# A change to a kernel

A Trainium2 kernel in Tile. Each change is traced through the code before it is run; then its result is given, and at the end why.

## The inputs

From the reference program:

~~~python
D_MODEL = 2048
BATCH = 1
SEQ = 256
DEPTH = 1
CHUNK = 64
QUERY_BLOCK = 128
SB_HEADS = 8
SB_HEAD_DIM = 128
MLA_HEADS = 8
MLA_NOPE_DIM = 128
MLA_ROPE_DIM = 64
MLA_V_DIM = 128
MLA_Q_RANK = 768
MLA_KV_RANK = 512
N_BRANCHES = 2
D_FF = -(-8 * D_MODEL // (3 * 256)) * 256
ROPE_THETA = 10000.0
NORM_EPS = 1e-6
NEG_INF = -1e30
SB_WIDTH = SB_HEADS * SB_HEAD_DIM
MLA_QK_DIM = MLA_NOPE_DIM + MLA_ROPE_DIM
IN_WIDTHS = [SB_WIDTH, SB_WIDTH, SB_WIDTH, MLA_Q_RANK, MLA_KV_RANK, MLA_ROPE_DIM, N_BRANCHES * D_MODEL]
D_IN = int(sum(IN_WIDTHS))
IN_OFFSETS = [int(o) for o in np.cumsum(IN_WIDTHS)[:-1]]
kernel_name = "sandwich_gated_stickbreaking_mla_swiglu"
_drawn_inputs = setup_inputs
def setup_inputs(seed: int = 0) -> dict:
    key = jax.random.key(seed)
    ks = jax.random.split(key, 20)
    f32 = jnp.float32
    def w(k, shape, fan_in):
        return jax.random.normal(k, shape, f32) * fan_in ** -0.5
    def gain(k, dim):
        return 1.0 + 0.1 * jax.random.normal(k, (DEPTH, dim), f32)
    x = jax.random.normal(ks[0], (BATCH, SEQ, D_MODEL), f32)
    offsets = jax.random.randint(ks[1], (BATCH, 1), 0, 4096) * CHUNK
    positions = (offsets + jnp.arange(SEQ, dtype=jnp.int32)[None, :]).astype(jnp.int32)
    return {
        "x": x,
        "positions": positions,
        "norm_pre_mix": gain(ks[2], D_MODEL),
        "w_in": w(ks[3], (DEPTH, D_MODEL, D_IN), D_MODEL),
        "b_gate": 0.1 * jax.random.normal(ks[4], (DEPTH, N_BRANCHES * D_MODEL), f32),
        "q_norm": gain(ks[5], MLA_Q_RANK),
        "w_uq": w(ks[6], (DEPTH, MLA_Q_RANK, MLA_HEADS * MLA_QK_DIM), MLA_Q_RANK),
        "kv_norm": gain(ks[7], MLA_KV_RANK),
        "w_ukv": w(ks[8], (DEPTH, MLA_KV_RANK, MLA_HEADS * (MLA_NOPE_DIM + MLA_V_DIM)), MLA_KV_RANK),
        "w_o_sb": w(ks[9], (DEPTH, SB_WIDTH, D_MODEL), SB_WIDTH),
        "w_o_mla": w(ks[10], (DEPTH, MLA_HEADS * MLA_V_DIM, D_MODEL), MLA_HEADS * MLA_V_DIM),
        "w_out": w(ks[11], (DEPTH, D_MODEL, D_MODEL), D_MODEL),
        "norm_post_mix": gain(ks[12], D_MODEL),
        "norm_pre_ffn": gain(ks[13], D_MODEL),
        "w_gate_up": w(ks[14], (DEPTH, D_MODEL, 2 * D_FF), D_MODEL),
        "w_down": w(ks[15], (DEPTH, D_FF, D_MODEL), D_FF),
        "norm_post_ffn": gain(ks[16], D_MODEL),
    }
def setup_inputs(seed=0):
    import zlib
    import numpy as np
    out = dict(_drawn_inputs(seed))
    spreads = {}
    factors = {'q_norm': 3.112}
    for name, (base, spread) in spreads.items():
        noise = np.random.default_rng([zlib.crc32(name.encode()), seed]).standard_normal(out[name].shape)
        drawn = base * np.exp(spread * noise) if base else spread * noise
        out[name] = __import__('jax').numpy.asarray(drawn.astype(out[name].dtype))
    for name, factor in factors.items():
        out[name] = (out[name] * factor).astype(out[name].dtype)
    return out
~~~

## The kernel

This version passes the check below. Parts that the changes do not touch are left out, as marked.

~~~python
import math
from contextlib import ExitStack
import numpy as np
import concourse.bass as bass
import concourse.tile as tile
from concourse import mybir
from concourse.masks import make_identity
from concourse._compat import with_exitstack
F32 = mybir.dt.float32
F32R = mybir.dt.float32r
I32 = mybir.dt.int32
AF = mybir.ActivationFunctionType
ALU = mybir.AluOpType
AX = mybir.AxisListType
P = 128
D = 2048
T = 256
NH = 8
KD = D // P
FF = 5632
KF = FF // P
EPS = 1e-6
COLS = (("norm_pre_mix", KD), ("q_norm", 6), ("kv_norm", 4), ("b_gate", 32), ("norm_pre_ffn", KD), ("inv_freq", 1))
NEG = -1e30
MAGIC = 1.5 * 2.0 ** 23
LIM = 0.49999997
LATE = 4
TURN = 7
GP = (1,)
HOLD = 1
SB_SCALE = 128 ** -0.5
MLA_SCALE = 192 ** -0.5
TWO_PI = 2.0 * math.pi
INV_2PI_BITS = 0x28BE60DB9391054A7F09D5F47D4D377036D8A5664F10E4107F9458EAF7AEF1586DC91B8E909374B8
INV_2PI_LEN = 320
def inv_two_pi_chunks(n):
    out, pos = [], 2
    for j in range(n):
        chunk = (INV_2PI_BITS >> (INV_2PI_LEN - pos - 12)) & 0xFFF
        out.append(float(chunk) * 2.0 ** -(pos + 12))
        pos += 12
    return out
@with_exitstack
def block_kernel(ctx: ExitStack, tc: tile.TileContext, a: dict, out: bass.AP):
    nc = tc.nc
    V, S, G, TE = nc.vector, nc.scalar, nc.gpsimd, nc.tensor
    const = ctx.enter_context(tc.tile_pool(name="const", bufs=1))
    big = ctx.enter_context(tc.tile_pool(name="big", bufs=1))
    wp = ctx.enter_context(tc.tile_pool(name="wp", bufs=3))
    sl = ctx.enter_context(tc.tile_pool(name="sl", bufs=52))
    tmp = ctx.enter_context(tc.tile_pool(name="tmp", bufs=2))
    pmm = ctx.enter_context(tc.tile_pool(name="pmm", bufs=2, space=bass.MemoryType.PSUM))
    pat = ctx.enter_context(tc.tile_pool(name="pat", bufs=4, space=bass.MemoryType.PSUM))
    def slot(name, dt=F32):
        return sl.tile([P, 2, T], dt, tag="slot", name=name)
    def at_bank(name):
        return pat.tile([P, 512], F32, tag="at", name=name)
    def mm_pair(name):
        return pmm.tile([P, 2, 512], F32, tag="mm", name=name)
    S.preload_act_table_set("sqrt_and_others")
    packed = const.tile([P, sum(n for _, n in COLS)], F32, tag="packed", name="packed")
    nc.sync.dma_start(packed, a["columns"])
    cols, at = {}, 0
    for name, n in COLS:
        cols[name] = packed[:, at:at + n]
        at += n
    gpre = cols["norm_pre_mix"]
    ones = const.tile([P, P], F32, tag="ones", name="ones")
    V.memset(ones, 1.0)
    streams, split_ins = {}, [None, None]
    def unit(stream, cols_n, cuts=1, eng=None, first=None):
        off = streams.get(stream, 0)
        streams[stream] = off + P * cols_n
        src = a[stream][off:off + P * cols_n].rearrange("(p c) -> p c", p=P)
        raw = wp.tile([P, 1024], F32, tag="raw", name=f"raw_{stream}_{off}", bufs=4)
        hi = wp.tile([P, 1024], F32R, tag="hi", name=f"hi_{stream}_{off}", bufs=4)
        lo = wp.tile([P, 1024], F32R, tag="lo", name=f"lo_{stream}_{off}", bufs=4)
        w = cols_n // cuts
        for c in range(cuts):
            cs = slice(c * w, c * w + w)
            if first:
                first(c)
            nc.sync.dma_start(raw[:, cs], src[:, cs])
            split_ins[0] = S.activation(hi[:, cs], raw[:, cs], AF.Copy)
            mi = (eng or V).tensor_tensor(lo[:, cs], raw[:, cs], hi[:, cs].bitcast(F32), op=ALU.subtract)
            if eng is None:
                split_ins[1] = mi
        return hi, lo
    xs = big.tile([P, KD, 2, T], F32R, tag="A", name="xs")
    xT = [None] * 8
    def load_x(k, n):
        if k % 2 == 0:
            xT[k // 2] = slot(f"xT{k // 2}")
        x_t = xT[k // 2]
        i = k % 2
        nc.sync.dma_start(x_t[:, i:i + n], a["xT"][:, k:k + n, :])
        for i in range(i, i + n):
            S.activation(xs[:, k, 0], x_t[:, i], AF.Copy, scale=gpre[:, k:k + 1])
            V.scalar_tensor_tensor(xs[:, k, 1], x_t[:, i], gpre[:, k:k + 1], xs[:, k, 0].bitcast(F32),
                                   op0=ALU.mult, op1=ALU.subtract)
            k += 1
    def rsqrt(r, v):
        t = slot("newton").rearrange("p a b -> p (a b)")[:, :r.free_size()]
        S.activation(r, v, AF.Sqrt)
        V.reciprocal(r, r)
        V.tensor_tensor(t, r, r, op=ALU.mult)
        V.tensor_tensor(t, t, v, op=ALU.mult)
        V.tensor_scalar(t, t, -0.5, 1.5, op0=ALU.mult, op1=ALU.add)
        V.tensor_tensor(r, r, t, op=ALU.mult)
    def row_sums(acc, name):
        ps = at_bank(f"{name}_row")
        TE.matmul(ps[:, :T], lhsT=ones, rhs=acc, start=True, stop=True)
        return ps[:, :T]
    def col_sums(acc, name):
        ps = at_bank(f"{name}_col")
        for t in range(2):
            TE.matmul(ps[:, t:t + 1], lhsT=acc[:, t * P:(t + 1) * P], rhs=ones[:, 0:1], start=t == 0, stop=True,
                      skip_group_check=True)
        return ps[:, 0:2]
    hooks, count = {}, [0]
    def at_unit(u, *fns):
        hooks.setdefault(u, []).extend(fns)
    def unit_done(mm):
        u = count[0]
        count[0] += 1
        with tc.issue_after(mm.ins), tc.issue_after(split_ins[0].ins), tc.issue_after(split_ins[1].ins):
            for fn in hooks.pop(u, ()):
                fn()
    def pair(name, stream, K, per, rhs, first=None, eng=None, middle=None, after=None):
        ps = mm_pair(f"{name}_ps")
        for u in range(K // per):
            cuts = (4 if u == 0 else 2) if first else 1
            with ExitStack() as order:
                if after and u >= after[0]:
                    for ins in after[1:]:
                        order.enter_context(tc.issue_after(ins))
                hi, lo = unit(stream, per * 2 * P, cuts, eng(u) if eng else None, first and (lambda c: first(u, c)))
            for i in range(per):
                k = u * per + i
                if middle and i == per // 2:
                    middle(u)
                for j in range(2):
                    o = (i * 2 + j) * P
                    r = rhs(k)
                    TE.matmul(ps[:, j, :], lhsT=hi[:, o:o + P], rhs=r, start=k == 0, stop=False,
                              skip_group_check=True)
                    mm = TE.matmul(ps[:, j, 0:T], lhsT=lo[:, o:o + P], rhs=r[:, 0], start=False, stop=k == K - 1,
                                   skip_group_check=True)
            unit_done(mm)
        return ps
    def fold(ps, row, out_t):
        tb = tmp.tile([P, 2, T], F32, tag="t2", name="tb", bufs=6)
        S.activation(tb, ps[:, :, T:], AF.Copy)
        V.tensor_tensor(out_t, ps[:, :, 0:T], tb, op=ALU.add)
        if row is not None:
            V.tensor_tensor(out_t, out_t, row[:, None, :].to_broadcast([P, 2, T]), op=ALU.mult)
    def token(name, stream, K, lhs, done=None):
        if done:
            ps = [mm_pair(f"{name}_ps{t}")[:, 0] for t in range(2)]
        else:
            both = mm_pair(f"{name}_ps")
            ps = [both[:, t] for t in range(2)]
        n = K // 2
        late = LATE if done else 0
        order = [(u, t) for u in range(n - late) for t in range(2)]
        order += [(u, t) for t in range(2) for u in range(n - late, n)]
        w = {}
        for u, t in order:
            if u not in w:
                w[u] = unit(stream, 1024)
            hi, lo = w[u]
            ts = slice(t * P, t * P + P)
            for i in range(2):
                k = u * 2 + i
                l = lhs(k)
                cs = slice(i * 512, i * 512 + 512)
                TE.matmul(ps[t], lhsT=l[:, 0, ts], rhs=hi[:, cs], start=k == 0, stop=False)
                TE.matmul(ps[t], lhsT=l[:, 1, ts], rhs=hi[:, cs], start=False, stop=False)
                mm = TE.matmul(ps[t], lhsT=l[:, 0, ts], rhs=lo[:, cs], start=False, stop=k == K - 1)
            if t == 1:
                unit_done(mm)
            if done and u == n - 1:
                done(ps[t], t)
        return ps
    xk = lambda k: xs[:, k]
    def load_first(u, c):
        if u == 0:
            load_x(c, 1)
        else:
            load_x(4 * u + 2 * c, 2)
    r0 = const.tile([P, T], F32, tag="r", name="r0")
    r0c = const.tile([P, 2], F32, tag="r0c", name="r0c")
# ... lines 193 to 195 left out
    r0c_sq = const.tile([P, 2], F32, tag="r0c_sq", name="r0c_sq")
    acc_x = []
    def x_stats():
        ssx = slot("ssx")
        for c in range(8):
            sq = ssx if c == 0 else tmp.tile([P, 2, T], F32, tag="t2", name=f"sq{c}", bufs=6)
            S.activation(sq, xT[c], AF.Square)
            if c:
                G.tensor_tensor(ssx, ssx, sq, op=ALU.add)
            yield
        acc = slot("ssx1")[:, 0]
        G.tensor_tensor(acc, ssx[:, 0], ssx[:, 1], op=ALU.add)
        acc_x.append(acc)
    def x_scale():
        acc = acc_x[0]
        v = slot("vx")[:, 0]
        V.tensor_scalar(v, row_sums(acc, "x"), 1.0 / D, EPS, op0=ALU.mult, op1=ALU.add)
        rsqrt(r0, v)
        vc = const.tile([P, 2], F32, tag="vxc", name="vxc")
        V.tensor_scalar(vc, col_sums(acc, "x"), 1.0 / D, EPS, op0=ALU.mult, op1=ALU.add)
        rsqrt(r0c, vc)
        V.tensor_tensor(r0_sq[:, 0], r0, r0, op=ALU.mult)
        V.tensor_tensor(r0c_sq, r0c, r0c, op=ALU.mult)
        V.tensor_scalar_mul(r0q, r0, SB_SCALE)
    ident = const.tile([P, P], F32, tag="ident", name="ident")
    negones = const.tile([P, P], F32, tag="negones", name="negones")
    negT = const.tile([P, P], F32, tag="negT", name="negT")
    negT_r = const.tile([P, P], F32R, tag="negT_r", name="negT_r")
    negones_r = const.tile([P, P], F32R, tag="negones_r", name="negones_r")
    perm = const.tile([P, P], F32, tag="perm", name="perm")
    mask = const.tile([P, 384], F32, tag="mask", name="mask")
    sgn = const.tile([P, 1], F32, tag="sgn", name="sgn")
# ... lines 228 to 234 left out
        G.affine_select(negT, negones, pattern=[[-1, P]], compare_op=ALU.is_ge, fill=0.0, base=0,
                        channel_multiplier=1)
# ... lines 237 to 249 left out
        V.tensor_tensor(a2, a1, ang, op=ALU.subtract)
        V.tensor_tensor(a1, a1, a2, op=ALU.subtract)
        V.tensor_tensor(a2, ang, a1, op=ALU.subtract)
        def wrap(t):
            V.tensor_scalar(pf, t, MAGIC, -MAGIC, op0=ALU.add, op1=ALU.add)
            V.tensor_tensor(t, t, pf, op=ALU.subtract)
# ... lines 256 to 260 left out
        V.tensor_tensor(turn, turn, pf, op=ALU.subtract)
# ... lines 262 to 276 left out
        S.activation(sint, turn, AF.Sin, scale=TWO_PI)
        S.activation(cost, cost, AF.Sin, scale=TWO_PI)
# ... lines 279 to 287 left out
    lat = {}
    for nm, n in (("q", 6), ("kv", 4)):
        acc = slot(f"acc_{nm}")[:, 0]
        g = cols[f"{nm}_norm"]
        for p in range(n // 2):
            first = nm == "q" and p == 0
            ps = pair(f"lat_{nm}{p}", "w_lat", KD, 4, xk, load_first if first else None)
            s = tmp.tile([P, 2, T], F32, tag="t2", name="s", bufs=6)
            fold(ps, None, s)
            sq = tmp.tile([P, 2, T], F32, tag="t2", name="sq", bufs=6)
# ... lines 298 to 310 left out
        lat[nm] = acc
    def rope_of(raw, name):
        ps = at_bank(f"{name}_sw")
        TE.matmul(ps[:, :T], lhsT=perm, rhs=raw, start=True, stop=True)
        u = tmp.tile([P, 2, T], F32, tag="t2", name="u", bufs=6)
        u1, u2 = u[:, 0], u[:, 1]
        V.tensor_tensor(u1, raw, cost, op=ALU.mult)
        V.tensor_tensor(u2, ps[:, :T], sint, op=ALU.mult)
        return u1, u2
    kps = at_bank("kr_ps")
    for u in range(2):
        hi, lo = unit("w_kr", 1024)
        for i in range(8):
            k = u * 8 + i
            TE.matmul(kps, lhsT=hi[:, i * P:i * P + P], rhs=xs[:, k], start=k == 0, stop=False, skip_group_check=True)
            mm = TE.matmul(kps[:, 0:T], lhsT=lo[:, i * P:i * P + P], rhs=xs[:, k, 0], start=False, stop=k == KD - 1,
                           skip_group_check=True)
        unit_done(mm)
    kraw = slot("kraw")[:, 0]
    def take_k():
        kb = slot("kb")[:, 0]
        S.activation(kb, kps[:, T:], AF.Copy)
        V.tensor_tensor(kraw, kps[:, 0:T], kb, op=ALU.add)
        V.tensor_tensor(kraw, kraw, r0, op=ALU.mult)
    at_unit(count[0] + 1, take_k)
    qsb, ksb, vsb = [], [], []
    def proj_q(p):
        ps = pair(f"q_sb{p}", "w_q", KD, 4, xk)
        t = slot(f"q_sb{p}")
        fold(ps, r0q, t)
        qsb.append(t)
    def proj_k(p):
        ps = pair(f"k_sb{p}", "w_k", KD, 4, xk)
        t = slot(f"k_sb{p}")
        fold(ps, r0, t)
        ksb.append(t)
    def proj_v(c):
        ps = token(f"v_sb{c}", "w_v", KD, xk)
        for t in range(2):
            v = slot(f"v_sb{c}{t}")
            V.tensor_scalar_mul(v.rearrange("p a b -> p (a b)"), ps[t], r0c[:, t:t + 1])
            vsb.append(v)
    def rope_k():
        u1, u2 = rope_of(kraw, "k")
        V.tensor_tensor(krr, u1, u2, op=ALU.add)
    at_unit(26, rope_k)
    rlat = slot("rlat")
    rq, rkv = rlat[:, 0], rlat[:, 1]
    rkvc = const.tile([P, 2], F32, tag="rkvc", name="rkvc")
    def lat_scale(r, sums, acc, r_x, r_x_sq, n, name, scale=None):
        v = slot(f"v_{name}").rearrange("p a b -> p (a b)")[:, :r.free_size()]
        V.scalar_tensor_tensor(v, sums(acc, name), 1.0 / n, r_x_sq, op0=ALU.mult, op1=ALU.mult)
        V.tensor_scalar_add(v, v, EPS)
        rsqrt(r, v)
        V.tensor_tensor(r, r, r_x, op=ALU.mult)
        if scale:
            V.tensor_scalar_mul(r, r, scale)
    at_unit(25, lambda: lat_scale(rq, row_sums, lat["q"], r0, r0_sq[:, 0], 768, "q", MLA_SCALE))
    at_unit(29, lambda: lat_scale(rkv, row_sums, lat["kv"], r0, r0_sq[:, 0], 512, "kv"))
    at_unit(32, lambda: lat_scale(rkvc, col_sums, lat["kv"], r0c, r0c_sq, 512, "kvc"))
    for p in range(4):
        proj_q(p)
    qn, kn, vm, qz = [], [], [], []
    for p in range(4):
        ps = pair(f"qn{p}", "w_uqn", 6, 3, lambda k: lat["q", k])
# ... lines 376 to 378 left out
    for p in range(4):
        z = slot(f"qz{p}")
        G.memset(z[64:128, 0], 0.0)
        G.memset(z[0:64, 1], 0.0)
        qz.append(z)
    def rope_q(p, s):
        for j in range(2):
            u1, u2 = rope_of(s[:, j], f"q{p}{j}")
            z = qz[2 * p + j]
            V.tensor_tensor(z[0:64, 0], u1[0:64], u2[0:64], op=ALU.add)
            V.tensor_tensor(z[64:128, 1], u1[64:128], u2[64:128], op=ALU.add)
    for p in range(2):
        ps = pair(f"qr{p}", "w_uqr", 6, 3, lambda k: lat["q", k])
        s = tmp.tile([P, 2, T], F32, tag="t2", name="s", bufs=6)
        fold(ps, rq, s)
        at_unit(count[0] + 1, lambda p=p, s=s: rope_q(p, s))
    for p in range(4):
        ps = pair(f"kn{p}", "w_ukn", 4, 4, lambda k: lat["kv", k])
        t = slot(f"kn{p}")
        fold(ps, rkv, t)
        kn.append(t)
    for c in range(2):
        ps = token(f"vm{c}", "w_ukv", 4, lambda k: lat["kv", k])
        for t in range(2):
            v = slot(f"vm{c}{t}")
            V.tensor_scalar_mul(v.rearrange("p a b -> p (a b)"), ps[t], rkvc[:, t:t + 1])
            vm.append(v)
    def vpart(v, h, t):
        return v[2 * (h // 4) + t].rearrange("p a b -> p (a b)")[:, (h % 4) * P:(h % 4) * P + P]
    def split_to(t, ps):
        S.activation(t[:, 0], ps, AF.Copy)
        V.tensor_tensor(t[:, 1], ps, t[:, 0].bitcast(F32), op=ALU.subtract)
    ymla, ysb = [None] * NH, [None] * NH
    part = {}
    def mla_scores(h):
        p, j = h // 2, h % 2
        q, k, z = qn[p][:, j], kn[p][:, j], qz[p][:, j]
        s = at_bank(f"s{h}")
        for l, r in ((q, k), (z, krr)):
            TE.matmul(s[:, 0:128], lhsT=l[:, 0:128], rhs=r[:, 0:128], start=r is k, stop=r is krr,
                      skip_group_check=True)
            TE.matmul(s[:, 128:384], lhsT=l[:, 128:256], rhs=r, start=False, stop=r is krr, skip_group_check=True)
        mx = tmp.tile([P, 4], F32, tag="mx", name="mx", bufs=3)
        e = slot(f"e{h}").rearrange("p a b -> p (a b)")[:, 0:384]
# ... lines 423 to 431 left out
    def mla_turn(h):
        e = part[h]
        pt = at_bank(f"pt{h}")
        for i, o in ((0, 0), (1, 128), (2, 256)):
            TE.transpose(pt[:, o:o + 128], e[:, i * 128:i * 128 + 128], ident)
        pT = slot(f"pT{h}").rearrange("p a b -> p (a b)")[:, 0:384]
        S.activation(pT, pt[:, 0:384], AF.Copy)
        part[h] = pT
    def mla_values(h):
        pT = part[h]
        y = at_bank(f"ym{h}")
        TE.matmul(y[:, 0:T], lhsT=vpart(vm, h, 0), rhs=pT[:, 0:256], start=True, stop=False, skip_group_check=True)
        TE.matmul(y[:, 128:T], lhsT=vpart(vm, h, 1), rhs=pT[:, 256:384], start=False, stop=True, skip_group_check=True)
        t = slot(f"ymla{h}", F32R)
        split_to(t, y[:, 0:T])
        ymla[h] = t
    last_exp = [None]
    def flat(t):
        return t.rearrange("p a b -> p (a b)")
    def below_diagonal(x):
        G.affine_select(x, x, pattern=[[0, 2], [1, P]], compare_op=ALU.is_gt, fill=0.0, base=0, channel_multiplier=-1)
# ... lines 453 to 521 left out
    for jj in range(16):
        ps = pair(f"gate{jj}", "w_gate", KD, 4, xk)
        t = slot(f"gate{jj}")
        fold(ps, r0, t)
        gates.append(t)
    xres = []
    for t in range(2):
        for n in range(4):
            x_t = slot(f"x{t}{n}")
            G.dma_start(x_t.rearrange("p a b -> p (a b)"), a["x"][t * P:(t + 1) * P, n * 512:(n + 1) * 512])
            xres.append(x_t)
    gpost = []
    for n in range(4):
        g_t = slot(f"gpost{n}")
        G.dma_start(g_t.rearrange("p a b -> p (a b)"),
                    a["norm_post_mix"][n * 512:(n + 1) * 512].partition_broadcast(P))
        G.tensor_scalar_mul(g_t, g_t, -1.0)
        gpost.append(g_t)
    gffn = []
    for n in range(4):
        g_t = slot(f"gffn{n}")
        G.dma_start(g_t.rearrange("p a b -> p (a b)"),
                    a["norm_pre_ffn"][n * 512:(n + 1) * 512].partition_broadcast(P))
        gffn.append(g_t)
    mixed = []
    for jj in range(16):
        gt = gates[jj]
        with tc.issue_after(last_exp[0].ins):
            for b in range(2):
                S.activation(gt[:, b], gt[:, b], AF.Sigmoid, bias=cols["b_gate"][:, 16 * b + jj:16 * b + jj + 1])
        ps = mm_pair(f"wo{jj}_ps")
        for u in range(2):
            hi, lo = unit("w_o", 1024)
            for i in range(4):
                k = u * 4 + i
                for j in range(2):
                    o = (i * 2 + j) * P
                    r = (ysb, ymla)[j][k]
                    TE.matmul(ps[:, j, :], lhsT=hi[:, o:o + P], rhs=r, start=k == 0, stop=False, skip_group_check=True)
                    mm = TE.matmul(ps[:, j, 0:T], lhsT=lo[:, o:o + P], rhs=r[:, 0], start=False, stop=k == 7,
                                   skip_group_check=True)
            unit_done(mm)
        s = tmp.tile([P, 2, T], F32, tag="t2", name="s", bufs=6)
        fold(ps, None, s)
        V.tensor_tensor(s, s, gt, op=ALU.mult)
        V.tensor_tensor(s[:, 0], s[:, 0], s[:, 1], op=ALU.add)
        m = slot(f"mixed{jj}", F32R)
# ... lines 569 to 571 left out
    ss1 = const.tile([P, 2, 4], F32, tag="ss1", name="ss1")
    ss2 = const.tile([P, 2, 4], F32, tag="ss2", name="ss2")
    mg, hres = {}, {}
    hs = big.tile([P, KD, 2, T], F32R, tag="A", name="hs")
    gf = cols["norm_pre_ffn"]
    def squares(ss, x, t, n):
        sq = tmp.tile([P, 512], F32, tag="t2", name="sqo", bufs=6)
        S.activation(sq, x, AF.Square, accum_out=ss[:, t, n:n + 1])
    ready = [None]
    def neg_rsqrt(ss, t, name, between=None):
        r, v, p, y = [const.tile([P, 1], F32, tag=f"{name}{i}{t}", name=f"{name}{i}{t}") for i in range(4)]
        V.tensor_reduce(p, ss[:, t, 0:3], axis=AX.X, op=ALU.add)
        V.tensor_scalar(p, p, 4.0 / D, 4.0 * EPS, op0=ALU.mult, op1=ALU.add)
        V.tensor_scalar(v, ss[:, t, 3:4], 4.0 / D, p, op0=ALU.mult, op1=ALU.add)
        act = S.activation(y, v, AF.Sqrt)
        if between:
            between()
        V.reciprocal(y, y)
        V.scalar_tensor_tensor(r, y, v, y, op0=ALU.mult, op1=ALU.mult)
        ready[0] = act.ins, V.scalar_tensor_tensor(r, r, 3.0, y, op0=ALU.subtract, op1=ALU.mult).ins
        return r
    def mg_part(ps, t, n):
        mg[t, n] = flat(slot(f"mg{t}{n}"))
        V.tensor_tensor(mg[t, n], ps, flat(gpost[n]), op=ALU.mult)
    r1s = [None, None]
    def after_mix(ps, t):
        squares(ss1, ps, t, 3)
        r1s[t] = neg_rsqrt(ss1, t, "r1", None if t else lambda: mg_part(ps, t, 3))
        if t == 0:
            for n in range(4):
                residual(0, n)
        else:
            tp = first_residual()
            with tc.issue_after(ready[0][1]):
                first_parts(tp)
                mg_part(ps, 1, 3)
                for n in range(1, 4):
                    turned(0, n)
    hgs = {}
    def residual(t, n):
        x_t = flat(xres[t * 4 + n])
        hres[t, n] = x_t
        V.scalar_tensor_tensor(x_t, mg[t, n], r1s[t], x_t, op0=ALU.mult, op1=ALU.add)
        hg = tmp.tile([P, 512], F32, tag="t2", name="hg", bufs=6)
        G.tensor_tensor(hg, x_t, flat(gffn[n]), op=ALU.mult)
        hgs[t, n] = hg
    def turned(t, n):
        ts = slice(t * P, t * P + P)
        tp = at_bank(f"tp{n}{t}")
        for kk in range(4):
            TE.transpose(tp[:, kk * P:kk * P + P], hgs[t, n][:, kk * P:kk * P + P], ident)
        ks = slice(4 * n, 4 * n + 4)
        tp = tp.rearrange("p (k t) -> p k t", t=P)
        S.activation(hs[:, ks, 0, ts], tp, AF.Copy)
        V.tensor_tensor(hs[:, ks, 1, ts], tp, hs[:, ks, 0, ts].bitcast(F32), op=ALU.subtract)
    def first_residual():
        x_t = flat(xres[4])
        hres[1, 0] = x_t
        tp = at_bank("tp01")
        for k in range(4):
            c = slice(k * P, k * P + P)
            h = V.scalar_tensor_tensor(x_t[:, c], mg[1, 0][:, c], r1s[1], x_t[:, c], op0=ALU.mult, op1=ALU.add)
            TE.transpose(tp[:, c], x_t[:, c], ident)
        ready[0] = ready[0][0], h.ins
        return tp
    def first_parts(tp):
        ts = slice(P, 2 * P)
        for k in range(4):
            S.activation(hs[:, k, 0, ts], tp[:, k * P:k * P + P], AF.Copy, scale=gf[:, k:k + 1])
        for k in range(4):
            V.scalar_tensor_tensor(hs[:, k, 1, ts], tp[:, k * P:k * P + P], gf[:, k:k + 1],
                                   hs[:, k, 0, ts].bitcast(F32), op0=ALU.mult, op1=ALU.subtract)
    def later_residual(u):
        if u < 3:
            residual(1, u + 1)
            turned(1, u + 1)
    at_unit(count[0] + 2, lambda: S.preload_act_table_set("sqrt_and_others"))
    for n in range(3):
        ps = token(f"wout{n}", "w_out", KD, lambda k: mixed[k])
        for t in range(2):
            squares(ss1, ps[t], t, n)
            mg_part(ps[t], t, n)
    at_unit(count[0] + TURN, lambda: turned(0, 0))
    token("wout3", "w_out", KD, lambda k: mixed[k], after_mix)
    r2 = const.tile([P, T], F32, tag="r", name="r2")
    def ffn_squares(t):
        for n in range(4):
            squares(ss2, hres[t, n], t, n)
    def ffn_scale():
        r2ps = at_bank("r2_ps")
        for t in range(2):
            r2c = neg_rsqrt(ss2, t, "r2")
            r2b = slot(f"r2b{t}")[:, 0, 0:P]
            V.tensor_scalar_mul(r2b, negones, r2c)
            TE.matmul(r2ps[:, t * P:t * P + P], lhsT=r2b, rhs=ident, start=t == 0, stop=True, skip_group_check=True)
        V.tensor_copy(r2, r2ps[:, :T])
    at_unit(count[0] + 4, lambda: ffn_squares(0))
    at_unit(count[0] + 5, lambda: ffn_squares(1))
    at_unit(count[0] + 6, ffn_scale)
    hid = []
    def hidden(f, ps):
        s = tmp.tile([P, 2, T], F32, tag="t2", name="s", bufs=6)
        fold(ps, r2, s)
        S.activation(s[:, 0], s[:, 0], AF.Silu)
        V.tensor_tensor(s[:, 0], s[:, 0], s[:, 1], op=ALU.mult)
        t = slot(f"hid{f}", F32R)
        S.activation(t[:, 0], s[:, 0], AF.Copy)
        V.tensor_tensor(t[:, 1], s[:, 0], t[:, 0].bitcast(F32), op=ALU.subtract)
        hid.append(t)
    r1_ready = ready[0]
    waiting = []
    for f in range(KF):
        waiting.append((f, pair(f"gu{f}", "w_gu", KD, 4, lambda k: hs[:, k], eng=(lambda u: G if u in GP else None) if f == 0 else None,
                                middle=later_residual if f == 0 else None,
                                after=(HOLD, *r1_ready) if f == 0 else None)))
        if f > 0:
            while waiting:
                hidden(*waiting.pop(0))
    at_unit(count[0] + 2, lambda: S.preload_act_table_set("sqrt_and_others"))
    fin = big.tile([P, 3, D], F32, tag="A", name="fin")
    gout, fo = [fin[:, 2, n * 512:(n + 1) * 512] for n in range(4)], {}
    G.dma_start(fin[:, 2], a["norm_post_ffn"].partition_broadcast(P))
    G.tensor_scalar_mul(fin[:, 2], fin[:, 2], -1.0)
    ss3 = const.tile([P, 2, 4], F32, tag="ss3", name="ss3")
    def fo_part(ps, t, n):
        fo[t, n] = fin[:, t, n * 512:(n + 1) * 512]
        V.tensor_tensor(fo[t, n], ps, gout[n], op=ALU.mult)
    def finish(ps, t):
        squares(ss3, ps, t, 3)
        r3 = neg_rsqrt(ss3, t, "r3", lambda: fo_part(ps, t, 3))
        for n in (3, 0, 1, 2):
            o = fo[t, n]
            if n == 3:
                S.activation(o, o, AF.Copy, scale=r3)
                G.tensor_tensor(o, o, hres[t, n], op=ALU.add)
            else:
                V.scalar_tensor_tensor(o, o, r3, hres[t, n], op0=ALU.mult, op1=ALU.add)
            (S if n == 3 else nc.sync).dma_start(out[t * P:(t + 1) * P, n * 512:(n + 1) * 512], o)
    for n in range(3):
        ps = token(f"wd{n}", "w_down", KF, lambda k: hid[k])
# ... lines 712 to 714 left out
    token("wd3", "w_down", KF, lambda k: hid[k], finish)
def _feature_units(w, order, per):
    k = w.shape[0] // P
    u = w.reshape(k // per, per, P, w.shape[1])[..., order]
    u = u.reshape(k // per, per, P, len(order) // 256, 256)
    return np.ascontiguousarray(u.transpose(3, 0, 2, 1, 4)).reshape(-1)
def _token_units(w):
    k, n = w.shape[0] // P, w.shape[1] // 512
    return np.ascontiguousarray(w.reshape(k // 2, 2, P, n, 512).transpose(3, 0, 2, 1, 4)).reshape(-1)
def _columns(v):
    return np.ascontiguousarray(v.reshape(-1, P).T)
def _lay_out(x, positions, norm_pre_mix, w_in, b_gate, q_norm, w_uq, kv_norm, w_ukv, w_o_sb, w_o_mla, w_out,
             norm_post_mix, norm_pre_ffn, w_gate_up, w_down, norm_post_ffn):
    ar = np.arange
    inv_freq = np.tile((10000.0 ** (-ar(32) / 32)).astype(np.float32), 4).reshape(P, 1)
    x2 = x.reshape(T, D)
    w = w_in[0]
    uq, ukv, gu = w_uq[0], w_ukv[0], w_gate_up[0]
    kr = w[:, 4352:4416]
    kr2 = np.concatenate([kr, kr], axis=1).reshape(2, 8, P, P).transpose(0, 2, 1, 3)
    j = ar(16)[:, None]
    gate_order = np.concatenate([4416 + j * P + ar(P), 4416 + D + j * P + ar(P)], axis=1).reshape(-1)
    uqh = uq.reshape(768, NH, 192)
    ukvh = ukv.reshape(512, NH, 256)
    wo = np.stack([w_o_sb[0], w_o_mla[0]], axis=1).reshape(8, P, 2, 16, P)
    wo = wo.reshape(2, 4, P, 2, 16, P).transpose(4, 0, 2, 1, 3, 5)
    jf = ar(KF)[:, None]
    gu_order = np.concatenate([jf * P + ar(P), FF + jf * P + ar(P)], axis=1).reshape(-1)
    return {
        "xT": np.ascontiguousarray(x2.T.reshape(KD, P, T).transpose(1, 0, 2)),
        "x": np.ascontiguousarray(x2),
        "positions": np.ascontiguousarray(positions.reshape(T)),
        "columns": np.ascontiguousarray(np.concatenate(
            [_columns(norm_pre_mix), _columns(q_norm), _columns(kv_norm), _columns(b_gate), _columns(norm_pre_ffn),
             inv_freq], axis=1)),
        "norm_pre_ffn": norm_pre_ffn.reshape(D),
        "norm_post_mix": norm_post_mix.reshape(D),
        "norm_post_ffn": norm_post_ffn.reshape(D),
        "w_lat": _feature_units(w, 3072 + ar(1280), 4),
        "w_kr": np.ascontiguousarray(kr2).reshape(-1),
        "w_q": _feature_units(w, ar(1024), 4),
        "w_k": _feature_units(w, 1024 + ar(1024), 4),
        "w_v": _token_units(w[:, 2048:3072]),
        "w_gate": _feature_units(w, gate_order, 4),
        "w_uqn": _feature_units(uqh[:, :, :128].reshape(768, 1024), ar(1024), 3),
        "w_uqr": _feature_units(uqh[:, :, 128:].reshape(768, 512), ar(512), 3),
        "w_ukn": _feature_units(ukvh[:, :, :128].reshape(512, 1024), ar(1024), 4),
        "w_ukv": _token_units(ukvh[:, :, 128:].reshape(512, 1024)),
        "w_o": np.ascontiguousarray(wo).reshape(-1),
        "w_out": _token_units(w_out[0]),
        "w_gu": _feature_units(gu, gu_order, 4),
        "w_down": _token_units(w_down[0]),
    }
def build(arrays):
    import concourse.bacc as bacc
    nc = bacc.Bacc("TRN2", target_bir_lowering=False, num_devices=1)
    a = {}
    for name, v in arrays.items():
        a[name] = nc.dram_tensor(f"in_{name}", v.shape, mybir.dt.from_np(v.dtype), kind="ExternalInput").ap()
    out = nc.dram_tensor("out_h", (T, D), F32, kind="ExternalOutput").ap()
    with tile.TileContext(nc) as tc:
        block_kernel(tc, a, out)
    return nc
def kernel(**inputs):
    from concourse.bass_utils import run_bass_kernel_spmd
    arrays = _lay_out(**{n: np.asarray(v) for n, v in inputs.items()})
    nc = build(arrays)
    r = run_bass_kernel_spmd(nc, [{f"in_{n}": v for n, v in arrays.items()}], core_ids=[0])
    return r.results[0]["out_h"].reshape(1, T, D)
~~~

## The check

Each version is built for the chip and then run in the instruction-level simulator with its race detector on. The run must end, and the outputs must be finite and agree with the reference within bounds. A version can fail by a data race, a semaphore race, a deadlock, NaN or inf, wrong values, a read of memory that it has not written, or a refusal by the build. The simulator fills memory that was never written with NaN and refuses most reads of bytes that still belong to an earlier tile. Tile gives a tile its slot at its first write; tiles of one tag take their slots in the order in which the code first writes them, while other ready work may be reordered; a deadlock over slots is found when the kernel is built.

## Change 1, to the kernel above

~~~diff
--- before.py
+++ after.py
@@ -25,9 +25,10 @@
 MAGIC = 1.5 * 2.0 ** 23
 LIM = 0.49999997
 LATE = 4
-TURN = 7
-GP = (1,)
-HOLD = 1
+AHEAD = 4
+HEAD0 = 6
+HEAD = 2
+TAIL = 2
 SB_SCALE = 128 ** -0.5
 MLA_SCALE = 192 ** -0.5
 TWO_PI = 2.0 * math.pi
@@ -174,15 +175,16 @@
                 k = u * 2 + i
                 l = lhs(k)
                 cs = slice(i * 512, i * 512 + 512)
-                TE.matmul(ps[t], lhsT=l[:, 0, ts], rhs=hi[:, cs], start=k == 0, stop=False)
-                TE.matmul(ps[t], lhsT=l[:, 1, ts], rhs=hi[:, cs], start=False, stop=False)
-                mm = TE.matmul(ps[t], lhsT=l[:, 0, ts], rhs=lo[:, cs], start=False, stop=k == K - 1)
+                TE.matmul(ps[t], lhsT=l[0][:, ts], rhs=hi[:, cs], start=k == 0, stop=False)
+                TE.matmul(ps[t], lhsT=l[1][:, ts], rhs=hi[:, cs], start=False, stop=False)
+                mm = TE.matmul(ps[t], lhsT=l[0][:, ts], rhs=lo[:, cs], start=False, stop=k == K - 1)
             if t == 1:
                 unit_done(mm)
             if done and u == n - 1:
                 done(ps[t], t)
         return ps
     xk = lambda k: xs[:, k]
+    halves = lambda x: (x[:, 0], x[:, 1])
     def load_first(u, c):
         if u == 0:
             load_x(c, 1)
@@ -345,7 +347,7 @@
         fold(ps, r0, t)
         ksb.append(t)
     def proj_v(c):
-        ps = token(f"v_sb{c}", "w_v", KD, xk)
+        ps = token(f"v_sb{c}", "w_v", KD, lambda k: halves(xk(k)))
         for t in range(2):
             v = slot(f"v_sb{c}{t}")
             V.tensor_scalar_mul(v.rearrange("p a b -> p (a b)"), ps[t], r0c[:, t:t + 1])
@@ -398,7 +400,7 @@
         fold(ps, rkv, t)
         kn.append(t)
     for c in range(2):
-        ps = token(f"vm{c}", "w_ukv", 4, lambda k: lat["kv", k])
+        ps = token(f"vm{c}", "w_ukv", 4, lambda k: halves(lat["kv", k]))
         for t in range(2):
             v = slot(f"vm{c}{t}")
             V.tensor_scalar_mul(v.rearrange("p a b -> p (a b)"), ps[t], rkvc[:, t:t + 1])
@@ -537,12 +539,6 @@
                     a["norm_post_mix"][n * 512:(n + 1) * 512].partition_broadcast(P))
         G.tensor_scalar_mul(g_t, g_t, -1.0)
         gpost.append(g_t)
-    gffn = []
-    for n in range(4):
-        g_t = slot(f"gffn{n}")
-        G.dma_start(g_t.rearrange("p a b -> p (a b)"),
-                    a["norm_pre_ffn"][n * 512:(n + 1) * 512].partition_broadcast(P))
-        gffn.append(g_t)
     mixed = []
     for jj in range(16):
         gt = gates[jj]
@@ -596,97 +592,109 @@
     r1s = [None, None]
     def after_mix(ps, t):
         squares(ss1, ps, t, 3)
-        r1s[t] = neg_rsqrt(ss1, t, "r1", None if t else lambda: mg_part(ps, t, 3))
-        if t == 0:
+        r1s[t] = neg_rsqrt(ss1, t, "r1", lambda: mg_part(ps, t, 3))
+        with tc.issue_after(ready[0][1]):
             for n in range(4):
-                residual(0, n)
-        else:
-            tp = first_residual()
-            with tc.issue_after(ready[0][1]):
-                first_parts(tp)
-                mg_part(ps, 1, 3)
-                for n in range(1, 4):
-                    turned(0, n)
-    hgs = {}
+                residual(t, n)
     def residual(t, n):
         x_t = flat(xres[t * 4 + n])
         hres[t, n] = x_t
         V.scalar_tensor_tensor(x_t, mg[t, n], r1s[t], x_t, op0=ALU.mult, op1=ALU.add)
-        hg = tmp.tile([P, 512], F32, tag="t2", name="hg", bufs=6)
-        G.tensor_tensor(hg, x_t, flat(gffn[n]), op=ALU.mult)
-        hgs[t, n] = hg
     def turned(t, n):
         ts = slice(t * P, t * P + P)
         tp = at_bank(f"tp{n}{t}")
         for kk in range(4):
-            TE.transpose(tp[:, kk * P:kk * P + P], hgs[t, n][:, kk * P:kk * P + P], ident)
+            TE.transpose(tp[:, kk * P:kk * P + P], hres[t, n][:, kk * P:kk * P + P], ident)
         ks = slice(4 * n, 4 * n + 4)
         tp = tp.rearrange("p (k t) -> p k t", t=P)
         S.activation(hs[:, ks, 0, ts], tp, AF.Copy)
         V.tensor_tensor(hs[:, ks, 1, ts], tp, hs[:, ks, 0, ts].bitcast(F32), op=ALU.subtract)
-    def first_residual():
-        x_t = flat(xres[4])
-        hres[1, 0] = x_t
-        tp = at_bank("tp01")
-        for k in range(4):
-            c = slice(k * P, k * P + P)
-            h = V.scalar_tensor_tensor(x_t[:, c], mg[1, 0][:, c], r1s[1], x_t[:, c], op0=ALU.mult, op1=ALU.add)
-            TE.transpose(tp[:, c], x_t[:, c], ident)
-        ready[0] = ready[0][0], h.ins
-        return tp
-    def first_parts(tp):
-        ts = slice(P, 2 * P)
-        for k in range(4):
-            S.activation(hs[:, k, 0, ts], tp[:, k * P:k * P + P], AF.Copy, scale=gf[:, k:k + 1])
-        for k in range(4):
-            V.scalar_tensor_tensor(hs[:, k, 1, ts], tp[:, k * P:k * P + P], gf[:, k:k + 1],
-                                   hs[:, k, 0, ts].bitcast(F32), op0=ALU.mult, op1=ALU.subtract)
-    def later_residual(u):
-        if u < 3:
-            residual(1, u + 1)
-            turned(1, u + 1)
     at_unit(count[0] + 2, lambda: S.preload_act_table_set("sqrt_and_others"))
     for n in range(3):
-        ps = token(f"wout{n}", "w_out", KD, lambda k: mixed[k])
+        ps = token(f"wout{n}", "w_out", KD, lambda k: halves(mixed[k]))
         for t in range(2):
             squares(ss1, ps[t], t, n)
             mg_part(ps[t], t, n)
-    at_unit(count[0] + TURN, lambda: turned(0, 0))
-    token("wout3", "w_out", KD, lambda k: mixed[k], after_mix)
-    r2 = const.tile([P, T], F32, tag="r", name="r2")
+    token("wout3", "w_out", KD, lambda k: halves(mixed[k]), after_mix)
+    r2s = [None, None]
     def ffn_squares(t):
         for n in range(4):
             squares(ss2, hres[t, n], t, n)
-    def ffn_scale():
-        r2ps = at_bank("r2_ps")
-        for t in range(2):
-            r2c = neg_rsqrt(ss2, t, "r2")
-            r2b = slot(f"r2b{t}")[:, 0, 0:P]
-            V.tensor_scalar_mul(r2b, negones, r2c)
-            TE.matmul(r2ps[:, t * P:t * P + P], lhsT=r2b, rhs=ident, start=t == 0, stop=True, skip_group_check=True)
-        V.tensor_copy(r2, r2ps[:, :T])
-    at_unit(count[0] + 4, lambda: ffn_squares(0))
-    at_unit(count[0] + 5, lambda: ffn_squares(1))
-    at_unit(count[0] + 6, ffn_scale)
+    def ffn_scale(t):
+        r2s[t] = const.tile([P, 1], F32, tag=f"r2p{t}", name=f"r2p{t}")
+        V.tensor_scalar_mul(r2s[t], neg_rsqrt(ss2, t, "r2"), -1.0)
     hid = []
-    def hidden(f, ps):
-        s = tmp.tile([P, 2, T], F32, tag="t2", name="s", bufs=6)
-        fold(ps, r2, s)
-        S.activation(s[:, 0], s[:, 0], AF.Silu)
-        V.tensor_tensor(s[:, 0], s[:, 0], s[:, 1], op=ALU.mult)
-        t = slot(f"hid{f}", F32R)
-        S.activation(t[:, 0], s[:, 0], AF.Copy)
-        V.tensor_tensor(t[:, 1], s[:, 0], t[:, 0].bitcast(F32), op=ALU.subtract)
-        hid.append(t)
-    r1_ready = ready[0]
-    waiting = []
-    for f in range(KF):
-        waiting.append((f, pair(f"gu{f}", "w_gu", KD, 4, lambda k: hs[:, k], eng=(lambda u: G if u in GP else None) if f == 0 else None,
-                                middle=later_residual if f == 0 else None,
-                                after=(HOLD, *r1_ready) if f == 0 else None)))
-        if f > 0:
-            while waiting:
-                hidden(*waiting.pop(0))
+    def up_unit(c, k):
+        off = streams.get("w_gu", 0)
+        streams["w_gu"] = off + P * 1024
+        src = a["w_gu"][off:off + P * 1024].rearrange("(p c) -> p c", p=P)
+        raw = wp.tile([P, 1024], F32, tag="raw", name=f"raw_w_gu_{off}", bufs=4)
+        nc.sync.dma_start(raw, src)
+        g = gf[:, k:k + 1]
+        if c == 0 and k < AHEAD:
+            hi, lo = [[flat(slot(f"{nm}_w_gu_{off}_{j}", F32R)) for j in range(2)] for nm in ("hi", "lo")]
+            for j in range(2):
+                cs = slice(j * 512, j * 512 + 512)
+                split_ins[0] = S.activation(hi[j], raw[:, cs], AF.Copy, scale=g)
+                split_ins[1] = V.scalar_tensor_tensor(lo[j], raw[:, cs], g, hi[j].bitcast(F32), op0=ALU.mult,
+                                                      op1=ALU.subtract)
+            return hi, lo
+        hi = wp.tile([P, 1024], F32R, tag="hi", name=f"hi_w_gu_{off}", bufs=4)
+        lo = wp.tile([P, 1024], F32R, tag="lo", name=f"lo_w_gu_{off}", bufs=4)
+        split_ins[0] = S.activation(hi, raw, AF.Copy, scale=g)
+        split_ins[1] = V.scalar_tensor_tensor(lo, raw, g, hi.bitcast(F32), op0=ALU.mult, op1=ALU.subtract)
+        return [[x[:, j * 512:j * 512 + 512] for j in range(2)] for x in (hi, lo)]
+    def up_out(ps, t, hts):
+        s = tmp.tile([P, 512], F32, tag="t2", name="s", bufs=6)
+        S.activation(s, ps[:, 0], AF.Silu, scale=r2s[t])
+        ht = tmp.tile([P, 512], F32, tag="t2", name="ht", bufs=6)
+        V.scalar_tensor_tensor(ht, ps[:, 1], r2s[t], s, op0=ALU.mult, op1=ALU.mult)
+        hts.append(ht)
+    def up_turn(c, hts, i):
+        tp = at_bank(f"ht{c}{i}")
+        for j in range(2):
+            f = 2 * i + j
+            for t in range(2):
+                o = j * T + t * P
+                TE.transpose(tp[:, o:o + P], hts[t][:, f * P:f * P + P], ident)
+        hi, lo = slot(f"hidh{c}{i}", F32R), slot(f"hidl{c}{i}", F32R)
+        tp = tp.rearrange("p (j t) -> p j t", j=2)
+        S.activation(hi, tp, AF.Copy)
+        V.tensor_tensor(lo, tp, hi.bitcast(F32), op=ALU.subtract)
+        for j in range(2):
+            hid.append((hi[:, j], lo[:, j]))
+    def up(c):
+        head, tail = (HEAD0 if c == 0 else HEAD), TAIL
+        order = [(k, t) for t in range(2) for k in range(head)]
+        order += [(k, t) for k in range(head, KD - tail) for t in range(2)]
+        order += [(k, t) for t in range(2) for k in range(KD - tail, KD)]
+        ps, w, hts = {}, {}, []
+        for k, t in order:
+            if t not in ps:
+                ps[t] = mm_pair(f"gu{c}_ps{t}")
+            if k not in w:
+                w[k] = up_unit(c, k)
+            if c == 0 and (t, k) in turns:
+                for n in turns[t, k]:
+                    turned(t, n)
+            hi, lo = w[k]
+            ts = slice(t * P, t * P + P)
+            for j in range(2):
+                TE.matmul(ps[t][:, j], lhsT=hs[:, k, 0, ts], rhs=hi[j], start=k == 0, stop=False)
+                TE.matmul(ps[t][:, j], lhsT=hs[:, k, 1, ts], rhs=hi[j], start=False, stop=False)
+                mm = TE.matmul(ps[t][:, j], lhsT=hs[:, k, 0, ts], rhs=lo[j], start=False, stop=k == KD - 1)
+            if t == 1:
+                unit_done(mm)
+            if k == KD - 1:
+                up_out(ps[t], t, hts)
+        for i in range(2):
+            at_unit(count[0] + 1 + i, lambda i=i: up_turn(c, hts, i))
+    turns = {(0, 0): (1,), (0, 2): (2,), (0, 4): (3,), (1, 0): (0, 1), (1, 3): (2,), (1, 6): (3,)}
+    for t in range(2):
+        at_unit(count[0] + 6 + t, lambda t=t: ffn_squares(t))
+        at_unit(count[0] + 8 + t, lambda t=t: ffn_scale(t))
+    for c in range(KF // 4):
+        up(c)
     at_unit(count[0] + 2, lambda: S.preload_act_table_set("sqrt_and_others"))
     fin = big.tile([P, 3, D], F32, tag="A", name="fin")
     gout, fo = [fin[:, 2, n * 512:(n + 1) * 512] for n in range(4)], {}
@@ -738,8 +746,6 @@
     ukvh = ukv.reshape(512, NH, 256)
     wo = np.stack([w_o_sb[0], w_o_mla[0]], axis=1).reshape(8, P, 2, 16, P)
     wo = wo.reshape(2, 4, P, 2, 16, P).transpose(4, 0, 2, 1, 3, 5)
-    jf = ar(KF)[:, None]
-    gu_order = np.concatenate([jf * P + ar(P), FF + jf * P + ar(P)], axis=1).reshape(-1)
     return {
         "xT": np.ascontiguousarray(x2.T.reshape(KD, P, T).transpose(1, 0, 2)),
         "x": np.ascontiguousarray(x2),
@@ -762,7 +768,7 @@
         "w_ukv": _token_units(ukvh[:, :, 128:].reshape(512, 1024)),
         "w_o": np.ascontiguousarray(wo).reshape(-1),
         "w_out": _token_units(w_out[0]),
-        "w_gu": _feature_units(gu, gu_order, 4),
+        "w_gu": np.ascontiguousarray(gu.reshape(KD, P, 2, KF // 4, 512).transpose(3, 0, 1, 2, 4)).reshape(-1),
         "w_down": _token_units(w_down[0]),
     }
 def build(arrays):
~~~

### Trace

1. The diff, hunk by hunk.
 - Constants: `TURN`, `GP`, `HOLD` go; `AHEAD = 4`, `HEAD0 = 6`, `HEAD = 2`, `TAIL = 2` come.
 - `token`: `l[:, 0, ts]` becomes `l[0][:, ts]`; new helper `halves`; `proj_v`, `vm`, `wout` callers wrapped.
 - `gffn`: four slots and their DMAs go.
 - `after_mix`: `residual(t, n)` for both t under an issue edge; `first_residual`, `first_parts`, `later_residual` and `hgs` go.
 - `turned`: transposes `hres` rather than `hgs`, banks of tag "at", writes `hs`.
 - The hook `at_unit(count[0] + TURN, lambda: turned(0, 0))` goes; `r2` becomes `r2s`, one [P, 1] per token half.
 - `hidden` and the `gu` pairs go; `up_unit`, `up_out`, `up_turn`, `up` and the table `turns` come, touching tags "slot", "raw", "hi", "lo", "mm", "at", "t2".
 - `_lay_out`: `w_gu` re-laid, `gu_order` gone.

2. Does the new indexing in `token` fit every caller? `halves(xs[:, k])` gives two [P, 256] views, so `l[0][:, ts]` is [P, 128], the same bytes as before. `lat["kv", k]` and `mixed[k]` were indexed `l[:, 0, ts]` before, so `halves` splits them alike. The `w_down` caller uses `hid[k]`, and `hid.append((hi[:, j], lo[:, j]))` supplies tuples of [P, 256]. All callers agree.

3. Does the weight layout match the reads? `gu.reshape(KD, P, 2, KF // 4, 512).transpose(3, 0, 1, 2, 4)` gives order (chunk 11, k 16, p 128, half 2, 512). One unit is 128 * 1024 elements, with gate in columns 0 to 511 and up in 512 to 1023. `up_unit` advances by `P * 1024`, and first uses run k = 0 to 15 in every `up(c)`, head, middle and tail alike. The order matches, and `ps[:, 0]` is the gate that receives Silu.

4. Is the norm arithmetic preserved? The gain is now in the weights: partition p of unit k is feature 128k + p, which is `gf[:, k:k + 1]`. `neg_rsqrt` has v = 4·mean and y about 1/(2·rms), so r = (v·y² − 3)·y = −2y = −1/rms; `ffn_scale` multiplies by −1.0. The token is now the PSUM partition, so a [P, 1] scale is the right shape for `S.activation(s, ps[:, 0], AF.Silu, scale=r2s[t])`. The algebra closes.

5. Is `r2s` set before `up_out` uses it? With n the count before `up(0)`, hooks fire at n + 8 and n + 9. A unit finishes once for each k at t == 1. When k = 15, t = 0 is reached, units 0 to 13 have finished, so both scales are already written. `ffn_squares` at n + 6 and n + 7 precede them, and `hres` was written by `residual` in `after_mix`. Closed.

6. Do the "slot" tiles fit 52? Around `wout3`: 16 `mixed`, 8 `xres`, 4 `gpost`, 8 `mg` make 36. The four ahead units need 4 * 2 * 2 = 16 tiles, total 52. Gates are finished before `wout`. At the end: 8 `hres` plus 11 * 2 * 2 = 44 hidden tiles make 52 again, the ahead weights and `mg` being dead by then. Both peaks fit exactly, and no later tile is needed to free an earlier one: `mixed` is released by `wout3`'s own matmuls.

7. PSUM. `mm_pair` has two buffers of two banks, and `ps[0]`, `ps[1]` hold one each. `ps[t][:, j]` is 512 fp32, one whole bank, so each `start=k == 0` clears only its own group's bits, as the Trainium skill's PSUM page describes for a bank. `gu0_ps0` follows `wout3_ps0`, read by `squares` and `mg_part`. `gu{c+1}_ps0` waits for both reads in `up_out`, which depend on nothing later. TensorE reads SBUF here and VectorE takes only one PSUM tensor per instruction. Legal.

8. Weights in wp: for c = 0 the head is k = 0 to 5 at t = 0; k = 0 to 3 live in slots and k = 4, 5 in "hi"/"lo" with four buffers. At k = 6 a third is taken and consumed at both t. No cycle. The last chunk's tail holds k = 14, 15 only.

9. Who writes `hs` before each read? `hs` is a new tile on tag "A" with `bufs=1`, in the bytes of `xs`. The only writer left is `turned(t, n)`, which writes `hs[:, 4n:4n + 4, :, ts]`. The removed writers are `first_parts`, `later_residual`, the loop in `after_mix` and the hook for `turned(0, 0)`. The new calls come from `turns[t, k]` alone.
 - (t, k) = (0, 0): `turned(0, 1)` writes k = 4 to 7, tokens 0 to 127.
 - (0, 2): `turned(0, 2)`, k = 8 to 11. (0, 4): `turned(0, 3)`, k = 12 to 15.
 - (1, 0): `turned(1, 0)` and `turned(1, 1)`, k = 0 to 7, tokens 128 to 255.
 - (1, 3): `turned(1, 2)`. (1, 6): `turned(1, 3)`, reached in the middle section before k = 12.
 Seven of eight blocks are written. `turned(0, 0)` is not in the table.

10. Is block (0, 0) written elsewhere? `after_mix` now calls only `residual(t, n)`, which writes `xres` slots. `at_unit` hooks around it carry `ffn_squares`, `ffn_scale`, `up_turn` and the table preload. The left-out parts 569 to 571 precede the allocation of `hs`, and 712 to 714 follow `up`, in the `wd` loop. `turned` is defined after the first and needed before the second. So no line writes `hs[:, 0:4, :, 0:128]`.

11. The first trip of `up(0)`: order starts (k, t) = (0, 0). `turned(0, 1)` is issued, giving `hs` its slot by its first write, and then `TE.matmul(ps[t][:, j], lhsT=hs[:, k, 0, ts], ...)` reads `hs[:, 0, 0, 0:128]`. Those bytes were last written as `xs` and never under `hs`. Trips k = 1, 2, 3 at t = 0 do the same, for both halves. No schedule supplies a writer, since none exists.

12. Remaining place: the last hidden blocks. `up(10)` sets `up_turn` at count + 1 and count + 2, during `wd0` units 1 and 2; hid[40] to hid[43] are looked up at units 20 and 21, by then appended. Two `ht` tiles and short-lived temporaries share six "t2" buffers without holding one another. Closed.

13. Weighing: the slot sums, banks, layout and scales close. The missing `turned(0, 0)` is certain on every schedule and is met at the first matmul of `up(0)`. The read is of bytes that still hold the earlier `xs` tile and were never written as `hs`, so the simulator should refuse it before any value could be compared. The forecast is a failure by a read of unwritten or foreign memory.

Verdict before the run: it reads memory that it has not written, or goes out of bounds (chance of passing: 3 in 100).

### Result

The version read memory that it had not written, or went out of bounds.

~~~text
RuntimeError: Attempt to read data for sbuf tensor hs_5282 (id: 861) accessed memory that's potentially conflicting with
  - xs_81 (line 90, id: 8)
~~~

## Trying a fix

Steps 9 to 11 found it: `hs_5282` (id 861) is read where no `turned(0, 0)` ever wrote, so those bytes still belong to `xs_81` (line 90, id 8). The table `turns` must supply block (0, 0) before the first matmul at (0, 0).

~~~diff
--- before.py
+++ after.py
@@ -690,5 +690,5 @@
         for i in range(2):
             at_unit(count[0] + 1 + i, lambda i=i: up_turn(c, hts, i))
-    turns = {(0, 0): (1,), (0, 2): (2,), (0, 4): (3,), (1, 0): (0, 1), (1, 3): (2,), (1, 6): (3,)}
+    turns = {(0, 0): (0, 1), (0, 2): (2,), (0, 4): (3,), (1, 0): (0, 1), (1, 3): (2,), (1, 6): (3,)}
     for t in range(2):
         at_unit(count[0] + 6 + t, lambda t=t: ffn_squares(t))
~~~

All eight blocks of `hs` now get a writer, traced before its first reader; `hres[0, 0]` is complete after `after_mix(ps, 0)`. The patch adds one "at" bank, released after its two reads, and no "slot" tile, so the count stays at 52. That exact fit, which left-out lines could upset, and faults in the later chunks hidden so far are the remaining risk, but the printed code shows none. Chance of passing: 88 in 100.

The patched version passed the check.

The run confirms that one added writer clears the refused read; the version was not run on a chip. The patch cures the fault. "must supply" in the cause is too strong: a hook in `wout3`, due after `after_mix` for t = 0, would also serve.

## Why change 1 failed

The rule is the stated check's: most reads of bytes that still belong to an earlier tile are refused, this matmul's among them. Tile can order a read only after writes that the code contains. Before the change the `TURN` hook supplied this one: it fired at unit 7 of `wout3`, after `residual(0, 0)`.

On a chip (not run), by the code, tokens 0 to 127 would use stale `xs` for features 0 to 511, giving wrong results without an error.

The trace in hindsight. Steps 9 to 11 decided it: the count of written blocks, the search for another writer, and the first trip of `up(0)`. The numbers recount: 36 plus 16 slots and 8 plus 44 slots both give 52; units 0 to 13 are finished before k = 15 at t = 0; hid[40] to hid[43] fall in units 20 and 21. The passing run of the patched version agrees with the slot sums, PSUM use and late hooks that the trace closed, since it leaves those lines as they are; it tests none of them alone. Step 10 placed the left-out lines by position only. Its statement that `after_mix` calls only `residual(t, n)` is false: it also calls `squares` and `neg_rsqrt`, and through the latter `mg_part`. None of these writes `hs`, so the step's conclusion holds.

To carry over. When a change moves or deletes writes of a tile, list every block the readers touch and find for each a write that the code places before the read, the block once served by a deleted hook included.
